# A change to a kernel

A Trainium2 kernel in raw Bass. Each change is traced through the code before it is run; then its result is given, and at the end why.

## The inputs

From the reference program:

~~~python
D_MODEL = 1024
BATCH = 1
SEQ = 512
DEPTH = 1
HEAD_DIM = 64
N_FOX_HEADS = 8
N_DIL_HEADS = 8
FOX_WIDTH = N_FOX_HEADS * HEAD_DIM
DIL_WIDTH = N_DIL_HEADS * HEAD_DIM
MIX_WIDTH = FOX_WIDTH + DIL_WIDTH
IN_WIDTH = 3 * FOX_WIDTH + N_FOX_HEADS + 3 * DIL_WIDTH
DILATION_PATTERNS = ((128, 1), (512, 4), (2048, 16))
Q_BLOCK = 128
RMS_EPS = 1e-6
NEG_INF = -1e30
PEER_HEADS = 8
PEER_NKEYS = 128
PEER_EXPERTS = PEER_NKEYS * PEER_NKEYS
PEER_TOPK = 16
PEER_QDIM = 256
PEER_HALF = PEER_QDIM // 2
PEER_CHUNK = 128
N_RET_HEADS = 8
RET_HEAD_DIM = D_MODEL // N_RET_HEADS
RET_WIDTH = N_RET_HEADS * RET_HEAD_DIM
RET_CHUNK = 128
ROPE_BASE = 10000.0
CONV_WIDTH = D_MODEL
CONV_GROUPS = 8
CONV_K = 3
FFN_HIDDEN = -(-8 * D_MODEL // (3 * 256)) * 256
EPS = 1e-6
N_MOD = 6
IN_SPLITS = [RET_WIDTH, RET_WIDTH, RET_WIDTH, RET_WIDTH,
             CONV_WIDTH, CONV_WIDTH, CONV_WIDTH,
             D_MODEL, D_MODEL]
IN_COLS = sum(IN_SPLITS)
_drawn_inputs = setup_inputs
def setup_inputs(seed=0):
    out = dict(first_inputs(seed))
    for name, value in second_inputs(seed + 1).items():
        if name != "x":
            out[name + "_2"] = value
    return out
def setup_inputs(seed=0):
    import zlib
    import numpy as np
    out = dict(_drawn_inputs(seed))
    spreads = {}
    factors = {'b_forget': 23.696,
     'ada_b_2': 3.128,
     'norm_mix_g_2': 8.0,
     'ret_w_out_2': 2.751,
     'norm_ffn_g_2': 64.0,
     'final_norm_g_2': 7.828}
    for name, (base, spread) in spreads.items():
        noise = np.random.default_rng([zlib.crc32(name.encode()), seed]).standard_normal(out[name].shape)
        drawn = base * np.exp(spread * noise) if base else spread * noise
        out[name] = __import__('jax').numpy.asarray(drawn.astype(out[name].dtype))
    for name, factor in factors.items():
        out[name] = (out[name] * factor).astype(out[name].dtype)
    return out
~~~

## The kernel

This version passes the check below. Parts that the changes do not touch are left out, as marked.

~~~python
from contextlib import ExitStack
import numpy as np
import concourse.bass as bass
from concourse import mybir
F32 = mybir.dt.float32
F32R = mybir.dt.float32r
BF16 = mybir.dt.bfloat16
F16 = mybir.dt.float16
I32 = mybir.dt.int32
U32 = mybir.dt.uint32
ALU = mybir.AluOpType
ACT = mybir.ActivationFunctionType
AX = mybir.AxisListType
T = 512
ND = 384
FAR = 1e30
LOWEST = -3.0e38
EPS = 1e-6
GATE_SCALE = 16384.0
NRAW = 6
LATE = 12
NW = 4
U_QKV, U_OUT, U_WQ, U_U, U_V, U_RET = 1, 25, 33, 49, 177, 305
# ... lines 24 to 40 left out
    def wait_ge(self, sem, value):
        if self.past.get(sem.num, 0) < value:
            self.past[sem.num] = value
            self.e.wait_ge(sem, value)
# ... lines 45 to 50 left out
class Feed:
    def __init__(self):
        self.load, self.high, self.low, self.unit, self.done = 0, 0, 0, 0, 0
# ... lines 54 to 64 left out
    def low_to(self, n):
        while self.low < min(n, UNITS) and self.room(self.low):
            yield from self.high_to(self.low + 1)
            yield ("low", self.low)
            yield from self.load_to(self.low + NRAW)
            self.low += 1
# ... lines 71 to 73 left out
    def next_unit(self):
        i = self.unit
        self.unit += 1
        yield from self.high_to(i + NW)
        yield from self.low_to(i + NW - 1)
# ... lines 79 to 119 left out
def timeline():
    feed, side, spare = Feed(), Beside(), Beside()
# ... lines 122 to 135 left out
        feed.done = us[-1] + 1
    def rms_add(r, k, half=None):
# ... lines 138 to 174 left out
        feed.unit = us[-1] + 1
        for half, together in ((0, us), (1, us if r < 4 else us[:2]), (1, () if r < 4 else us[2:])):
# ... lines 177 to 184 left out
        feed.done = us[-1] + 1
# ... lines 186 to 217 left out
    feed.done = 2
# ... lines 219 to 261 left out
        at = {}
# ... lines 263 to 317 left out
    feed.done = U_OUT + 3
# ... lines 319 to 324 left out
    feed.done = U_OUT + 4
# ... lines 326 to 337 left out
    dot = dots()
# ... lines 339 to 410 left out
    def background():
        yield from routes
        yield from spare.rest()
        yield ("mod_end", 0)
# ... lines 415 to 417 left out
        yield ("gate_turn", 0)
        yield 3.0
        more, due, dots_due = iter(()), 0.0, 0.0
        for n in range(98):
            if n in (0, 32):
                more, due = route_more(n // 32 + 1), 0.0
            if n in (30, 62):
                for piece in more:
                    yield piece
                yield ("gate_turn", n // 32 + 1)
            if n % 2 and n > 2:
                yield ("grid", n - 3)
                yield ("grid", n - 2)
# ... lines 431 to 433 left out
            if 0 <= n - 1 < 96:
                yield ("weigh", n - 1)
# ... lines 436 to 448 left out
    for i in range(128):
# ... lines 450 to 453 left out
        if i == 0:
            yield ("key", 15)
            yield ("token", 14)
            yield ("token", 15)
# ... lines 458 to 460 left out
        yield ("hidden", i)
        if i in (1, 2):
            yield ("rows", i - 1)
        if i == 126:
            yield from activate(0)
            yield from activate(1)
            yield ("active_low", 0)
    def prepare():
        yield ("angle",)
        yield 8
        for s in range(2):
            for part in range(3):
# ... lines 473 to 478 stand in the diff
                yield ("gather_v", s + 5)
            if s < LATE:
                yield ("dot_late", s)
            else:
                yield ("axpy", s - LATE)
            if s == LATE - 1:
                yield ("dots_end", 1)
# ... lines 486 to 489 left out
    yield from activate(2)
    yield ("active_low", 1)
    side.start(axpys())
    for i in range(124):
        yield from feed.next_unit()
        for d in range(8):
            yield ("tile", U_V + i, d)
            if d == 7:
                feed.done = U_V + i + 1
            if i > 3:
                yield from side.tick()
        yield from activate(i + 3)
# ... lines 502 to 527 stand in the diff
    yield ("warm", 6, 0)
    for half in range(2):
        yield ("root", 4, half)
# ... lines 531 to 533 left out
    def project(h):
        u = U_RET + 4 * h
        if h == 0:
            yield from in_halves([u, u + 1, u + 2], 4, 2)
            yield ("rope", h, 0)
            yield ("r_copy", h)
            yield ("rope", h, 1)
            yield ("rope_low", h, 0)
            yield ("rope_low", h, 1)
            yield from group(u + 3)
        else:
            yield from group(u)
            yield ("rope", h, 0)
            yield ("rope_low", h, 0)
            yield from group(u + 1)
            yield ("rope", h, 1)
            yield ("rope_low", h, 1)
# ... lines 551 to 553 left out
        yield ("r_turn", h)
# ... lines 555 to 639 left out
    for m in range(7):
        for k in range(NF):
            if n % 8 == 0:
                yield from feed.next_unit()
            yield ("down", m, k, U_DOWN + n // 8, n % 8, None)
            if n % 8 == 7:
                feed.done = U_DOWN + n // 8 + 1
# ... lines 647 to 650 left out
    yield ("table", 1)
    for half in range(2):
        for k in range(NF):
            if half == 0 and (n + k) % 8 == 0:
                yield from feed.next_unit()
# ... lines 656 to 669 left out
def activate(i):
    if i % 4 == 0 and i // 4 + 1 < 32:
        yield ("fetch", i // 4 + 1)
    yield ("activate", i)
def build_program(nc, x, wts, ut, vt, skt, small, cst, dmat, augd, pos, adat, crow, un, out):
    ctx = ExitStack()
    with ctx:
        base = -(-nc.sbuf_base // 64) * 64
        F = 106
        def sem(name):
            return ctx.enter_context(nc.semaphore(name))
        def at(name, kb, shape, dt):
            return nc.alloc_sbuf_tensor_at(name, shape, dt, offset=base + int(kb * 1024))
# ... lines 683 to 690 left out
        ones = at("ones", 57, [128, 128], F32)
        sm = at("sm", 57.75, [128, 121], F32)
        eps = at("eps", 58.25, [128, 1], F32)
# ... lines 694 to 699 stand in the diff
        SI = at("SI", 59, [128, 128], U32)
        HS = at("HS", 59.5, [128, 128], F32)
        XH = at("XH", 60, [128, 8, T], F32R)
        XL = at("XL", 76, [128, 8, T], F32R)
        TB = [at(f"T{i}", 92 + 2 * i, [128, T], F32) for i in range(7)]
        P = [ctx.enter_context(nc.psum_tensor(f"P{i}", [128, T], F32)) for i in range(8)]
        G1, G2, GF, GM, GN, GE = (sm[:, 8 * i:8 * i + 8] for i in range(6))
        ADB, CW, BF = sm[:, 48:96], sm[:, 96:120], sm[0:8, 120:121]
        SH_M, GT_M, SH_F, GT_F = mod[:, 0:8], mod[:, 16:24], mod[:, 24:32], mod[:, 40:48]
        XIN = at("XIN", F, [128, 8, T], F32)
        XG = at("XG", F + 16, [128, 8, T], F32R)
        XGL = [at(f"XGL{i}", F + (32, 34, 44, 46, 80, 82, 84, 86)[i], [128, T], F32R) for i in range(8)]
# ... lines 712 to 721 left out
        MH = at("MH", F + 16, [128, 8, T], F32R)
        ML = at("ML", F + 32, [128, 8, T], F32R)
        QK = [[at(f"QK{g}{i}", F + 48 + 16 * g + 4 * i, [128, 2, T], F32R) for i in range(4)] for g in range(2)]
        VV = [[at(f"VV{g}{i}", F + 80 + 4 * g + 2 * i, [128, 4, 128], F32R) for i in range(2)] for g in range(2)]
        hT = at("hT", F, [128, 8, T], F32)
        adr = nc.dram_tensor("adram", [2, 8, T], F32, kind="Internal").ap()
        cd = nc.dram_tensor("cdram", [2, 8, T], F32, kind="Internal").ap()
# ... lines 729 to 753 left out
        GTL = [at(f"GTL{i}", F + (82.25, 79)[i], [128, 128], F32) for i in range(2)]
# ... lines 755 to 757 left out
        HID = [at(f"HID{i}", F + 84.75 + 3 * i, [128, 2, ND], F32) for i in range(2)]
        XT = at("XT", F + 90.75, [128, 1024], F32)
        CAN = at("CAN", F + 75, [128, 8, 80], F32)
# ... lines 761 to 773 stand in the diff
        SIN = at("SIN", F + 92, [128, T], F32)
        PI = at("PI", F + 84, [128, T], I32)
        VR = [[at(f"VR{i}{j}", F + 16 + 4 * i + 2 * j, [128, 4, 128], F32R) for j in range(2)] for i in range(2)]
# ... lines 777 to 779 left out
        RH = at("RH", F + 32, [128, 8, T], F32R)
        RL = at("RL", F + 48, [128, 8, T], F32R)
        QR = [[at(f"QR{i}{j}", F + 64 + 8 * i + 2 * j, [128, T], F32R) for j in range(4)] for i in range(2)]
# ... lines 783 to 790 left out
        CH = at("CH", F + 64, [128, 8, T], F32R)
        CL = at("CL", F + 80, [128, 8, T], F32R)
# ... lines 793 to 816 left out
        d_grid = [sem(f"d_grid{i}") for i in range(2)]
        d_gi = [sem(f"d_gi{i}") for i in range(2)]
# ... lines 819 to 821 left out
        s_const, s_sq, s_sum, s_ones = sem("s_const"), sem("s_sq"), sem("s_sum"), sem("s_ones")
# ... lines 823 to 839 left out
        s_oml = sem("s_oml")
        s_hot, s_om, s_grid, s_gs, s_gelu = sem("s_hot"), sem("s_om"), sem("s_grid"), sem("s_gs"), sem("s_gelu")
        s_act, s_ah, s_al = sem("s_act"), sem("s_ah"), sem("s_al")
# ... lines 843 to 848 stand in the diff
        s_ones2, s_root1, s_r1 = sem("s_onesr"), sem("s_root1"), sem("s_r1")
        s_rope, s_qrh, s_qrl, s_rcopy = sem("s_rope"), sem("s_qrh"), sem("s_qrl"), sem("s_rcopy")
        s_rt, s_rcen, s_vrh, s_vrl, s_silu = sem("s_rt"), sem("s_rcen"), sem("s_vrh"), sem("s_vrl"), sem("s_silu")
# ... lines 852 to 868 left out
                return (2, 3, 6)[j]
            return 6 if (g, j) == (1, 2) else (3 * g + j) % 2
        def square_slot(k):
# ... lines 872 to 879 stand in the diff
        nth_root = (1, 2, 4, 5, 3)
        root_of = (0, 1, 4, 2)
        nth_row = (0, 8, 16, 32)
# ... lines 883 to 925 left out
        def wait_room(port, i):
            if apart(i):
                port.wait_ge(s_used, (U_OUT + 2, U_V + 4, U_MIX)[apart(i)[0]])
# ... lines 929 to 934 left out
        def _(e):
# ... lines 936 to 948 left out
            def load(i):
# ... lines 950 to 953 left out
                elif i < U_V:
                    src = ut[i - U_U]
                elif i < U_RET:
                    src = vt[i - U_V]
# ... lines 958 to 984 left out
            def again():
                s.wait_ge(s_val, 15)
                for j in range(4):
                    s.wait_ge(d_x[j], 16)
                    e.dma_start(hT[:, 2 * j:2 * j + 2, :], xt[:, 2 * j:2 * j + 2, :]).then_inc(d_x[j], 16)
# ... lines 990 to 993 left out
            def hidden(i):
# ... lines 995 to 1001 left out
            def grid(n):
                if n % 4 == 3:
                    g = n // 4
# ... lines 1005 to 1011 stand in the diff
                if g % 2 == 0:
# ... lines 1013 to 1020 stand in the diff
            def angle():
                s.wait_ge(s_used, U_V)
                s.wait_ge(d_hid[0], 16 * 32)
                s.wait_ge(d_hid[1], 16 * 32)
                e.dma_start(PI[:, :], pos.partition_broadcast(128)).then_inc(d_sk, 16)
            def mod_load(n):
# ... lines 1027 to 1042 left out
            def r_turn(h):
# ... lines 1044 to 1048 left out
            def stored(q, half):
# ... lines 1050 to 1054 left out
                e.dma_start(ot[:, w, cols(half)], hT[:, w, cols(half)]).then_inc(d_x[2 * q + half], 16)
# ... lines 1056 to 1058 left out
            work = {f.__name__: f for f in (
                begin, begin_more, begin_rest, load, slopes, positions, forget, again, subkeys, hidden, grid, fetch,
                angle, mod_load, r_turn, stored, store_end)}
# ... lines 1062 to 1065 left out
        def _(e):
            p = Port(e)
            def product(bank, u, c, H, L, start, stop):
                wh, wl = wh_of(u), wl_of(u)
                w = slice(c * 128, c * 128 + 128)
                e.matmul(bank, wh[:, w], H, start=start, stop=False)
                e.matmul(bank, wh[:, w], L, start=False, stop=False)
                return e.matmul(bank, wl[:, w], H, start=False, stop=stop)
# ... lines 1074 to 1161 left out
            def gate_bank(u):
                m, j = divmod(u - U_GATE, 4)
                kind = (0, 2, 1, 3)[j] if m == 7 else j
                if m == 0:
                    p.wait_ge(*((s_cv, 7), (s_cc, 7), (s_cv, 8), (s_cc, 8))[kind])
                elif m == 1:
                    p.wait_ge(*((s_cu, 8), (s_cu, 7), (s_cc, 1), (s_cu, 1))[kind])
                else:
                    p.wait_ge((s_ga, s_ma, s_gb, s_mb)[kind], m - 1)
# ... lines 1171 to 1185 left out
            def tile(u, k):
                if k == 0 or U_OUT <= u < U_OUT + 4:
                    p.wait_ge(low_sem(u), LOW_COUNT[u])
                H, L, last = XH[:, k, :], XL[:, k, :], 7
                first = k == 0
                if u < 4:
                    bank = qkv_bank(u)
                    H, L = XG[:, k, :], XGL[k][:, :]
# ... lines 1194 to 1197 left out
                elif u < U_WQ:
                    bank = out_bank(u)
                    H, L = MH[:, k, :], ML[:, k, :]
# ... lines 1201 to 1206 left out
                elif u < U_V:
                    bank = u_bank(u)
                    H, L = H[:, 0:ND], L[:, 0:ND]
# ... lines 1210 to 1223 left out
                elif u < U_MIX:
                    bank, kind = gate_bank(u)
                    if kind == 1:
                        H, L = RH[:, k, :], RL[:, k, :]
                        p.wait_ge(s_rl, k + 1)
                    elif kind == 3:
                        H, L = CH[:, k, :], CL[:, k, :]
# ... lines 1231 to 1241 left out
            def tile_half(u, k, half):
# ... lines 1243 to 1245 left out
                H, L = XH[:, k, w], XL[:, k, w]
                if u < U_WQ:
                    bank = out_bank(u)
                    H, L = MH[:, k, w], ML[:, k, w]
# ... lines 1250 to 1271 left out
            def ones_(r, j, half):
                p.wait_ge(s_const, 1)
                w = cols(half)
                done = s_half_p if half == 0 else s_ones
                bank = P[ones_bank[r]]
                if j == 0:
# ... lines 1278 to 1286 left out
                    e.matmul(bank[:, w], ones[:, :], square_slot(0)[:, w], start=True, stop=False).then_inc(done, 1)
                else:
                    wait_square(p, r, 7, half)
                    e.matmul(bank[:, w], ones[:, :], square_slot(7)[:, w], start=False, stop=True).then_inc(done, 1)
            def v_turn(g, t):
                p.wait_ge(s_vcopy, g + 1)
                p.wait_ge(s_const, 2)
# ... lines 1294 to 1347 left out
            def token(hp):
# ... lines 1349 to 1356 left out
            def rows(half):
                p.wait_ge(s_sc, 16 + half)
                p.wait_ge(s_qpl, 16 + half)
                for i, part in ((6, XH), (7, XL)):
# ... lines 1361 to 1366 left out
            def gate_turn(tb):
# ... lines 1368 to 1376 left out
            def grid(n):
# ... lines 1378 to 1393 left out
            def warm(n, bank):
                p.wait_ge(s_const, 1)
# ... lines 1396 to 1398 left out
                    e.matmul(P[bank][:, 0:128], ones[:, :], ones[:, :], start=True, stop=True)
            def ones2(half):
                w = cols(half)
# ... lines 1402 to 1415 stand in the diff
                p.wait_ge(s_rcopy, h + 1)
                if h:
# ... lines 1418 to 1451 left out
            def down(m, k, u, c, half):
# ... lines 1453 to 1464 left out
                H, L = ffn_part(k)
                t = product(P[bank][:, w], u, c, H[:, w], L[:, w], k == 0, k == NF - 1)
# ... lines 1467 to 1473 left out
            work = {f.__name__: f for f in (
                tile, tile_half, v_turn, scores, turn, values, key, token, rows, rows_turn, gate_turn, grid, warm, ones2, first_ones,
                r_turn, r_scores, r_values, r_root, down)}
# ... lines 1477 to 1481 left out
        def _(e):
# ... lines 1483 to 1487 left out
            def tt(dst, a, b, op):
                return e.tensor_tensor(dst, a, b, op)
            def stt(dst, a, scalar, b, op0, op1):
                return e.scalar_tensor_tensor(out=dst, in0=a, scalar=scalar, in1=b, op0=op0, op1=op1)
            def constants():
                e.memset(ones[:, :], 1.0)
                e.memset(eps[:, :], EPS)
                e.memset(eps2[:, :], EPS * EPS).then_inc(s_const, 1)
# ... lines 1496 to 1525 left out
                e.reciprocal(RR[r][:, w], RT[r][:, w]).then_inc(s_half_v if half == 0 else s_factor, 1)
            def norm(n, k, half):
# ... lines 1528 to 1540 stand in the diff
                stt(t, src[:, k, w], gain[:, k:k + 1], factor[:, w], ALU.mult,
                    ALU.mult).then_inc(s_half_v if half == 0 else s_t, 1)
            def norm_low(n, k, half):
                w = cols(half)
                if half == 0:
                    v.wait_ge(s_half_a, half_a["norm", n, k, 0])
# ... lines 1547 to 1553 stand in the diff
                    shift = (SH_M, SH_F)[n - 2]
                    stt(XL[:, k, w], t, shift[:, k:k + 1], H, ALU.add, ALU.subtract).then_inc(done, 1)
            def masks():
# ... lines 1557 to 1559 left out
                e.tensor_copy(invf[:, :], CS[:, 1792:1793]).then_inc(s_const, 1)
# ... lines 1561 to 1590 left out
            def qk_split(g, j):
                q = QK[g % 2]
                bank = P[qkv_home(g, j)]
                for half in range(2):
                    src = bank[64 * half:64 * half + 64, :]
                    H, L = q[2 * j][0:64, half, :], q[2 * j + 1][0:64, half, :]
                    v.wait_ge(s_qkh, 4 * g + 2 * j + half + 1)
                    if j == 0:
                        stt(L, src, -0.125, H.bitcast(F32), ALU.mult, ALU.subtract).then_inc(s_qkl, 1)
                    else:
                        tt(L, src, H.bitcast(F32), ALU.subtract).then_inc(s_qkl, 1)
            def v_turn(g, t):
                src = P[4 + t % 2][:, :].rearrange("p (b c) -> p b c", b=4)
                H, L = VV[g % 2]
                v.wait_ge(s_vh, g + 1)
                tt(L[:, :, :], src, H[:, :, :].bitcast(F32), ALU.subtract).then_inc(s_tr[t % 2], 1)
            def soft(n, g, h, qb):
# ... lines 1608 to 1610 left out
                v.wait_ge(s_const, 3 if dilated(g) else 4)
# ... lines 1612 to 1615 left out
            def normal(n, g, h, qb):
# ... lines 1617 to 1620 left out
                if dilated(g):
                    v.wait_ge(s_const, 4)
                    step(e.tensor_tensor_reduce(out=p_[:, 0:kw], in0=p_[:, 0:kw], in1=CNT[:, (3 - qb) * 128:T],
                                                scale=1.0, scalar=0.0, op0=ALU.mult, op1=ALU.add,
# ... lines 1625 to 1639 left out
            def values(g, h, t, tv):
                rows = slice(64 * h, 64 * h + 64)
# ... lines 1642 to 1644 left out
            def mixed(m, half):
# ... lines 1646 to 1651 left out
                tt(hT[:, m, w], P[m % 4][:, w], hT[:, m, w], ALU.add).then_inc(s_half_v if half == 0 else s_h, 1)
# ... lines 1653 to 1694 left out
            def gate(tb):
# ... lines 1696 to 1746 left out
            def rows(half):
# ... lines 1748 to 1750 left out
            def sparse_index():
# ... lines 1752 to 1755 left out
            def dot(n):
# ... lines 1757 to 1761 left out
            def dot_late(r):
                b, n = GV[r % 6], 128 - LATE + r
                v.wait_ge(d_row[r % 6], 16 * row_count_v(r))
                e.tensor_tensor_reduce(out=b[:, :], in0=b[:, :], in1=XT[:, :], scale=1.0, scalar=0.0, op0=ALU.mult,
                                       op1=ALU.add, accum_out=HS[:, n:n + 1]).then_inc(s_rows, 1)
            def dots_end(part):
# ... lines 1768 to 1770 left out
            def axpy(n):
# ... lines 1772 to 1778 left out
            def gate_turn(tb):
# ... lines 1780 to 1803 left out
            def weigh(n):
# ... lines 1805 to 1811 left out
            def activate_(i):
# ... lines 1813 to 1817 left out
                v.wait_ge(d_gi[n % 2], 16 * (n // 2 + 1))
                v.wait_ge(d_hi[g % 2], 16 * (g // 2 + 1))
                tt(t.rearrange("p (g t) -> p g t", g=24), HI[g % 2][:, j, :].rearrange("p (g t) -> p g t", g=24),
                   GI[n % 2][:, :, o:o + 16], ALU.mult).then_inc(s_act, 1)
            def active_low(i):
                t = TB[2 + i % 3][:, 0:ND]
                v.wait_ge(s_ah, i + 1)
# ... lines 1825 to 1835 stand in the diff
                own()
                if part == 0:
                    step(e.tensor_scalar(qn[:, :], ang[:, :], float(1.0 / (2 * np.pi)), shift, ALU.mult,
# ... lines 1839 to 1843 left out
                elif part == 1:
                    step(stt(dst[:, :], qn[:, :], -6.28125, ang[:, :], ALU.mult, ALU.add).then_inc(s_v, 1))
                    own()
                    step(stt(dst[:, :], qn[:, :], -float(np.float32(0.0019350051879882812)), dst[:, :], ALU.mult,
                             ALU.add).then_inc(s_v, 1))
                else:
                    step(stt(dst[:, :], qn[:, :], -float(rest), dst[:, :], ALU.mult, ALU.add).then_inc(s_v, 1))
                    own()
                    if shift:
                        step(e.tensor_scalar(dst[:, :], dst[:, :], float(np.pi / 2), None, ALU.add).then_inc(s_v, 1))
                        own()
                    e.tensor_scalar(dst[:, :], dst[:, :], float(np.float32(3.1415925)), float(np.float32(-3.1415925)),
                                    ALU.min, ALU.max).then_inc(s_arg, 1)
            def rotation_end():
# ... lines 1858 to 1860 left out
            def mod_part(n):
                if n >= NM:
# ... lines 1863 to 1867 left out
                    e.tensor_tensor_reduce(out=a[:, :], in0=a[:, :], in1=cb[:, 512 * half:512 * half + 512], scale=1.0,
                                           scalar=0.0, op0=ALU.mult, op1=ALU.add,
                                           accum_out=MP[:, at_:at_ + 1]).then_inc(s_msum, 1)
            def mod_end(i):
# ... lines 1872 to 1881 left out
                if i == 0:
                    own()
                    step(tt(gmod[:, g], gmod[:, g], GF, ALU.mult).then_inc(s_v, 1))
                last["gmod", i] = step.n
            def second(d):
                v.wait_ge(s_y, d + 1)
                tt(hT[:, d, :], P[d][:, :], hT[:, d, :], ALU.add).then_inc(s_h, 1)
            def sum2(i, k):
                acc = square_slot2(i, 0)
                v.wait_ge(s_sq2[i], k + 1)
                if k > 1:
                    v.wait_ge(s_sum2[i], k - 1)
                tt(acc[:, :], acc[:, :], square_slot2(i, k)[:, :], ALU.add).then_inc(s_sum2[i], 1)
            def first_norm(half):
# ... lines 1896 to 1898 left out
            def rope(h, j):
# ... lines 1900 to 1913 left out
            def rope_low(h, j):
                v.wait_ge(s_qrh, 2 * h + j + 1)
                H, L = QR[h % 2][2 * j], QR[h % 2][2 * j + 1]
                tt(L[:, :], RU[j][:, :], H[:, :].bitcast(F32), ALU.subtract).then_inc(s_qrl, 1)
            def r_turn(h):
# ... lines 1919 to 1929 left out
                H, L = VR[h % 2]
                v.wait_ge(s_vrh, h + 1)
                tt(L[:, :, :], u4, H[:, :, :].bitcast(F32), ALU.subtract).then_inc(s_vrl, 1)
# ... lines 1933 to 1946 left out
            def r_first(k):
                v.wait_ge(s_r1, 2)
                step(stt(hT[:, k, :], hT[:, k, :], GF[:, k:k + 1], R1[:, :], ALU.mult, ALU.mult).then_inc(s_v, 1))
# ... lines 1950 to 2003 left out
            def merged(m):
                v.wait_ge(s_xh, 24 + m + 1)
                v.wait_ge(s_mg, m + 1)
                tt(XL[:, m, :], MG[:, m, :], XH[:, m, :].bitcast(F32), ALU.subtract).then_inc(s_xl, 1)
            def remixed(m, half):
# ... lines 2009 to 2015 left out
                stt(hT[:, m, w], P[m % 4][:, w], GT_M[:, m:m + 1], hT[:, m, w], ALU.mult,
                    ALU.add).then_inc(s_half_v if half == 0 else s_h, 1)
            def ffn_up(m):
                g = TB[m % 5]
                H, L = ffn_part(m)
# ... lines 2021 to 2024 left out
                tt(L, g[:, :], H.bitcast(F32), ALU.subtract).then_inc(s_fl, 1)
            def added(m, half):
# ... lines 2027 to 2035 left out
                stt(hT[:, m, w], P[bank][:, w], GT_F[:, m:m + 1], hT[:, m, w], ALU.mult,
                    ALU.add).then_inc(s_half_v if half == 0 else s_h, 1)
            def stored(q, half):
# ... lines 2039 to 2041 left out
                rows = hT[:, 4 * q:4 * q + 4, w]
                tt(rows, rows, RR[3][:, w].unsqueeze(1).to_broadcast([128, 4, T // 2]),
                   ALU.mult).then_inc(s_half_v if half == 0 else s_h, 1)
# ... lines 2045 to 2051 stand in the diff
            for name, *a in timeline():
                if name in work:
                    work[name](*a)
        @block.scalar
        def _(e):
            c = Port(e)
            def copy(dst, src):
                return e.activation(dst, src, ACT.Copy)
            def high(i):
                c.wait_ge(d_w[i % NRAW], 16 * (i // NRAW + 1))
                wait_room(c, i)
                copy(wh_of(i)[:, :], RAW[i % NRAW][:, :]).then_inc(s_high, 1)
            def gained(k):
                c.wait_ge(d_x[k // 2], 16)
                c.wait_ge(d_small, 16)
                e.activation(XG[:, k, :], XIN[:, k, :], ACT.Copy, scale=G1[:, k:k + 1]).then_inc(s_xg, 1)
            def near():
                c.wait_ge(d_masks, 16)
                c.wait_ge(s_t, 8)
                copy(MDB[:, :], CS[:, 768:1280]).then_inc(s_const, 1)
            def counts():
                copy(CNT[:, :], CS[:, 256:768])
                copy(MCB[:, :], CS[:, 1280:1792]).then_inc(s_const, 1)
            def square(r, k, half):
# ... lines 2076 to 2084 left out
                src = XIN if r == 0 else hT
                e.activation(square_slot(k)[:, w], src[:, k, w], ACT.Square).then_inc(s_half_a if half == 0 else s_sq, 1)
            def root(r, half):
# ... lines 2088 to 2091 left out
                else:
# ... lines 2093 to 2096 left out
                    src, least = P[ones_bank[r]], eps
                c.wait_ge(s_const, 1)
                e.activation(RT[r][:, w], src[:, w], ACT.Sqrt, bias=least[:, 0:1],
                             scale=1.0 / 1024).then_inc(s_half_a if half == 0 else s_root, 1)
            def gain(k, half):
# ... lines 2102 to 2106 left out
                e.activation(hT[:, k, w], hT[:, k, w], ACT.Copy, scale=GE[:, k:k + 1]).then_inc(s_gain, 1)
            def table(n):
                c.wait_ge(s_const, 1)
                e.activation(early[:, n:n + 1], eps[:, 0:1], ACT.Sqrt)
            def norm(n, k, half):
# ... lines 2112 to 2115 left out
                    c.wait_ge(s_t, 8 * n + k + 1)
                done = s_half_a if half == 0 else s_xh
                if n == 0:
# ... lines 2119 to 2128 stand in the diff
                    e.activation(CA[1][:, :], CA[1][:, :], ACT.Exp).then_inc(s_fox_a, 1)
                    c.wait_ge(s_fox_a, 1)
                    e.activation(CA[2][:, :], CA[1][:, :], ACT.Ln, bias=1.0).then_inc(s_fox_a, 1)
                elif part == 1:
                    c.wait_ge(s_fox_v, 6)
                    copy(CR[0][:, :], CA[0][:, :]).then_inc(s_fox_a, 1)
            def qk_split(g, j):
# ... lines 2136 to 2142 left out
                else:
                    c.wait_ge(s_const, 2)
                for half in range(2):
                    H, src = QK[g % 2][2 * j][0:64, half, :], bank[64 * half:64 * half + 64, :]
                    if j == 0:
                        e.activation(H, src, ACT.Copy, scale=-0.125).then_inc(s_qkh, 1)
                    else:
                        copy(H, src).then_inc(s_qkh, 1)
            def v_copy(g):
# ... lines 2152 to 2157 left out
                copy(TB[6 - g % 2][:, :], P[qkv_home(g, 2)][:, :]).then_inc(s_vcopy, 1)
            def v_turn(g, t):
# ... lines 2160 to 2162 left out
                copy(VV[g % 2][0][:, :, :], P[4 + t % 2][:, :].rearrange("p (b c) -> p b c", b=4)).then_inc(s_vh, 1)
            def soft(n, g, h, qb):
# ... lines 2165 to 2169 left out
                dst, src = TB[n % 5][:, 0:kw], score_bank(n)[:, 0:kw]
                if dilated(g):
                    e.activation(dst, src, ACT.Exp, bias=st[:, j:j + 1], scale=-1.0).then_inc(s_exp, 1)
                else:
                    e.activation(dst, src, ACT.Exp, bias=st[:, j:j + 1], scale=-1.0,
                                 accum_out=st[:, j + 2:j + 3]).then_inc(s_exp, 1)
            def turn(n, g, h, qb, t):
# ... lines 2177 to 2183 left out
                copy(turned(PTH, n // 4, qb), src).then_inc(s_pth, 1)
            def values(g, h, t, tv):
                rows = slice(64 * h, 64 * h + 64)
                c.wait_ge(s_val, 2 * g + h + 1)
                copy(MH[rows, place(g), :], P[6][rows, :]).then_inc(s_mh, 1)
            def subkeys(i):
                c.wait_ge(d_sk, 16)
                w = slice(1024 * i, 1024 * i + 1024)
                copy(SKH[:, w], SKR[:, w]).then_inc(s_skh, 1)
            def query(hp):
# ... lines 2194 to 2196 left out
                copy(QPH[hp % 2][:, :], P[hp % 4][:, :]).then_inc(s_qph, 1)
            def key(hp):
# ... lines 2199 to 2201 left out
                copy(TB[hp % 2][:, :], P[4 + hp % 2][:, :]).then_inc(s_keyc, 1)
            def token(hp):
# ... lines 2204 to 2209 left out
            def rows(half):
                c.wait_ge(s_tok, 17 + half)
                copy(XT[:, 512 * half:512 * half + 512], P[6][:, :]).then_inc(s_sc, 1)
            def dots_end(part):
# ... lines 2214 to 2216 left out
            def gate(tb):
# ... lines 2218 to 2220 left out
            def gate_turn(tb):
                c.wait_ge(s_gt, tb + 1)
                copy(IT[:, 32 * tb:32 * tb + 32, :, :].rearrange("p n a t -> p a n t"),
                     P[4][:, 0:256].rearrange("p (a n t) -> p a n t", a=2, t=4)).then_inc(s_it, 1)
            def weigh(n):
# ... lines 2226 to 2229 left out
                for j in range(4):
                    r, o = divmod(j, 2)
                    at_ = 4 * (n % 32) + j
                    t = e.activation(OM[n % 2][:, 1, r, :, o], OE[n % 3][:, 0, r, :, o], ACT.Copy,
                                     scale=GTL[n // 32 % 2][:, at_:at_ + 1])
                t.then_inc(s_oml, 1)
            def grid(n):
# ... lines 2237 to 2239 left out
                if g >= 2:
                    c.wait_ge(d_grid[g % 2], 16 * (g // 2))
                e.activation(GS[g % 2][:, :, o:o + 4].rearrange("p i t -> p t i"),
                             P[6 + n % 2][:, :].rearrange("p (t i) -> p t i", t=4), ACT.Copy,
                             scale=1.0 / GATE_SCALE).then_inc(s_gs, 1)
            def hidden(i):
# ... lines 2246 to 2252 left out
            def activate_(i):
# ... lines 2254 to 2257 left out
                elif i >= 4:
                    c.wait_ge(s_used, U_V + i - 3)
                copy(AH[i % 4][:, :], TB[2 + i % 3][:, 0:ND]).then_inc(s_ah, 1)
            def mod_load(n):
# ... lines 2262 to 2265 left out
            def mod_part(n):
# ... lines 2267 to 2272 left out
            def rotation(i, part):
                if part == 2:
                    dst = (SIN, COS)[i]
                    c.wait_ge(s_arg, i + 1)
                    e.activation(dst[:, :], dst[:, :], ACT.Sin).then_inc(s_sin, 1)
            def square2(i, k):
                c.wait_ge(s_h, 8 + k + 1)
                if k > 2:
                    c.wait_ge(s_sum2[i], k - 2)
                dst = square_slot2(i, k)[:, :]
# ... lines 2283 to 2289 stand in the diff
            def rope(h, j):
                c.wait_ge(s_rope, 2 * h + j + 1)
                if h >= 2:
                    c.wait_ge(s_rsc, 4 * (h - 1))
                copy(QR[h % 2][2 * j][:, :], RU[j][:, :]).then_inc(s_qrh, 1)
            def r_copy(h):
# ... lines 2296 to 2298 left out
                copy(TB[0][:, :], P[ret_home(h, 2)][:, :]).then_inc(s_rcopy, 1)
            def r_turn(h):
# ... lines 2301 to 2303 left out
                copy(VR[h % 2][0][:, :, :], TB[1][:, :].rearrange("p (b c) -> p b c", b=4)).then_inc(s_vrh, 1)
# ... lines 2305 to 2308 left out
            def r_decay(h, kb):
# ... lines 2310 to 2313 left out
                copy(SRH[:, offs[kb]:offs[kb + 1]], TB[5 + n % 2][:, 0:T - 128 * kb]).then_inc(s_srh, 1)
            def r_values(h):
# ... lines 2316 to 2318 left out
                e.activation(RSQ[:, :], P[4][:, :], ACT.Square).then_inc(s_rsq, 1)
            def r_root(h):
# ... lines 2321 to 2323 left out
                e.activation(RQ[:, :], P[5][:, :], ACT.Sqrt, bias=eps[:, 0:1], scale=1.0 / 128).then_inc(s_rroot, 1)
            def r_end(h):
                c.wait_ge(s_ry, h + 1)
                copy(RH[:, h, :], TB[2 + h % 2][:, :]).then_inc(s_rh, 1)
            def conv_c(m):
# ... lines 2329 to 2331 left out
                copy(TB[m % 2][:, :], P[conv_banks(m)[1]][:, :]).then_inc(s_cc, 1)
            def conv_begin():
                c.wait_ge(s_rones, 8)
            def conv(m):
                c.wait_ge(s_cv, m + 1)
                copy(CH[:, m, :], TB[m % 2][:, :]).then_inc(s_ch, 1)
# ... lines 2338 to 2347 left out
            def merged(m):
                c.wait_ge(s_mg, m + 1)
                c.wait_ge(s_used, U_GATE + 30)
                copy(XH[:, m, :], MG[:, m, :]).then_inc(s_xh, 1)
# ... lines 2352 to 2355 left out
                e.activation(TB[m % 5][:, :], P[2 * (m % 2)][:, :], ACT.Silu).then_inc(s_fs, 1)
            def ffn_up(m):
                c.wait_ge(s_fu, m + 1)
# ... lines 2359 to 2365 stand in the diff
            for name, *a in timeline():
                if name in work:
                    work[name](*a)
        @block.gpsimd
        def _(e):
# ... lines 2371 to 2398 left out
            def mod_part(n):
# ... lines 2400 to 2418 left out
            def gather_v(n):
                g.wait_ge(s_used, U_V)
                g.wait_ge(s_rows, rows_done(n - 6) if n > 5 else 130 - LATE)
                table, s = (un, 128 - LATE + n) if n < LATE else (vt.rearrange("a b d -> (a b) d"), n - LATE)
                e.indirect_dma_start(GV[n % 6][:, :], None, table, bass.IndirectOffsetOnAxis(
# ... lines 2424 to 2511 left out
~~~

## The check

Each version is built for the chip and then run in the instruction-level simulator with its race detector on. The run must end, and the outputs must be finite and agree with the reference within bounds. A version can fail by a data race, a semaphore race, a deadlock, NaN or inf, wrong values, a read of memory that it has not written, or a refusal by the build. The simulator fills memory that was never written with NaN and refuses most reads of bytes that still belong to an earlier tile.

## Change 1, to the kernel above

~~~diff
--- before.py
+++ after.py
@@ -473,6 +473,8 @@
                 yield ("rotation", s, part)
                 yield 8
         yield ("rotation_end",)
+        yield 8
+        yield ("both_gains",)
     def axpys():
         for s in range(LATE + 128):
             if s + 5 < LATE + 128:
@@ -502,26 +504,31 @@
         yield ("active_low", i + 2)
         if i == 123:
             yield ("active_low", 126)
-            yield from activate(127)
-            yield ("active_low", 127)
     yield from side.rest()
-    for i in range(124, 128):
+    yield from feed.next_unit()
+    yield from feed.low_to(U_V + 128)
+    yield from activate(127)
+    yield ("active_low", 127)
+    for i in range(3):
         yield from feed.next_unit()
+    for i in range(124, 127):
+        yield ("tile", U_V + i, 0)
     for d in range(8):
-        for i in range(124, 128):
-            yield ("tile", U_V + i, d)
+        if d < 7:
+            for i in range(124, 127):
+                yield ("tile", U_V + i, d + 1)
+        yield ("tile", U_V + 127, d)
         yield ("rows_turn", d)
         yield ("second", d)
-        for s in range(2):
+        for s in (1, 0):
             yield ("square2", s, d)
         if d > 1:
-            for s in range(2):
+            for s in (1, 0):
                 yield ("sum2", s, d - 1)
         if d == 0:
-            yield ("table", 0)
             yield from feed.low_to(U_RET + 3)
     feed.done = U_RET
-    yield ("warm", 9, 0)
+    yield ("warm", 7, 0)
     yield ("ones2", 0)
     yield ("ones2", 1)
     yield ("first_ones",)
@@ -694,6 +701,7 @@
         eps2 = at("eps2", 58.3125, [128, 1], F32)
         early = at("early", 58.34375, [128, 4], F32)
         mod = at("mod", 58.375, [128, 48], F32)
+        gboth = at("gboth", 57.5, [128, 8], F32)
         gmod = at("gmod", 58.5625, [128, 16], F32)
         st = at("st", 58.625, [128, 64], F32)
         invf = at("invf", 58.875, [128, 1], F32)
@@ -761,13 +769,12 @@
         OE = [at(f"OE{i}", F + (60, 62, 98.75)[i], [128, 2, 2, 128, 2], F16) for i in range(3)]
         OM = [at(f"OM{i}", 96 + 2 * i, [128, 2, 2, 128, 2], F16) for i in range(2)]
         GS = [at(f"GS{i}", F + 16 + 8 * i, [128, 128, 16], F32) for i in range(2)]
-        dg = nc.dram_tensor("gdram", [24, 128, 128, 16], F32, kind="Internal").ap()
+        dg = nc.dram_tensor("gdram", [16, 128, 24, 128], F32, kind="Internal").ap()
         dh = nc.dram_tensor("hdram", [32, 128, 4, ND], F32, kind="Internal").ap()
         GI = [at(f"GI{i}", F + (16, 49)[i], [128, 24, 128], F32) for i in range(2)]
         HI = [at(f"HI{i}", F + 28 + 6 * i, [128, 4, ND], F32) for i in range(2)]
         AH = [at(f"AH{i}", F + (40, 41.5, 43, 86)[i], [128, ND], F32R) for i in range(4)]
         AL = [at(f"AL{i}", F + (44.5, 46, 47.5, 87.5)[i], [128, ND], F32R) for i in range(4)]
-        ones_eps = at("ones_eps", F + 69, [128, 128], F32)
         SUM = at("SUM", F + 70, [128, 1024], F32)
         GV = [at(f"GV{i}", 60 + 4 * i, [128, 1024], F32) for i in range(6)]
         COS = at("COS", F + 90, [128, T], F32)
@@ -843,6 +850,7 @@
         s_arg, s_sin = sem("s_arg"), sem("s_sin")
         s_csil, s_mprod, s_msum = sem("s_csil"), sem("s_mprod"), sem("s_msum")
         s_rows = sem("s_rows")
+        s_both = sem("s_both")
         s_y = sem("s_y")
         s_sq2 = [sem(f"s_sqr{i}") for i in range(2)]
         s_sum2 = [sem(f"s_sumr{i}") for i in range(2)]
@@ -872,8 +880,8 @@
             return TB[0] if k == 0 else TB[4] if k == 7 else TB[1 + (k - 1) % 3]
         def square_slot2(s, k):
             return ((TB[0], TB[4])[s] if k == 0 else ((TB[2], TB[1]), (TB[5], TB[3]))[s][k % 2])
-        def norm_slot(k):
-            return TB[1 + k % 3]
+        def norm_slot(k, n=0):
+            return TB[(2, 3, 1)[k % 3] if n == 2 else 1 + k % 3]
         def ret_home(h, j):
             return (0, 1, 7, 5)[j] if h == 0 else (0, 1, 6)[(4 * (h - 1) + j) % 3]
         ones_bank = (0, 4, 4, 4)
@@ -1005,7 +1013,8 @@
                     s.wait_ge(s_gs, n + 1)
                     if g >= 2:
                         s.wait_ge(d_grid[g % 2], 16 * (g // 2))
-                    e.dma_start(dg[g], GS[g % 2][:, :, :]).then_inc(d_grid[g % 2], 16)
+                    e.dma_start(dg[:, :, g, :].rearrange("j p x -> p j x"), GS[g % 2][:, :, :].rearrange(
+                        "p (j i) t -> p j (i t)", j=16)).then_inc(d_grid[g % 2], 16)
             def fetch(g):
                 if g >= 2:
                     s.wait_ge(s_act, 4 * (g - 1))
@@ -1013,8 +1022,7 @@
                     s.wait_ge(d_grid[0], 16 * 12)
                     s.wait_ge(d_grid[1], 16 * 12)
                     n = g // 2
-                    e.dma_start(GI[n % 2][:, :, :], dg[:, :, 8 * n:8 * n + 8, :].rearrange(
-                        "g p i t -> p g (i t)")).then_inc(d_gi[n % 2], 16)
+                    e.dma_start(GI[n % 2][:, :, :], dg[n]).then_inc(d_gi[n % 2], 16)
                 s.wait_ge(d_hid[0], 16 * (g + 1))
                 s.wait_ge(d_hid[1], 16 * (g + 1))
                 e.dma_start(HI[g % 2][:, :, :], dh[g]).then_inc(d_hi[g % 2], 16)
@@ -1402,14 +1410,12 @@
                 p.wait_ge(s_h, 10 + half)
                 p.wait_ge(s_sum2[1], 6)
                 e.matmul(P[1 + half][:, w], ones[:, :], TB[4][:, w], start=True, stop=False)
-                p.wait_ge(s_sum2[0], 6)
-                e.matmul(P[1 + half][:, w], ones_eps[:, :], TB[0][:, w], start=False, stop=False)
-                p.wait_ge(s_sq2[0], 8)
-                e.matmul(P[1 + half][:, w], ones_eps[:, :], square_slot2(0, 7)[:, w], start=False, stop=False)
                 p.wait_ge(s_sq2[1], 8)
                 e.matmul(P[1 + half][:, w], ones[:, :], square_slot2(1, 7)[:, w], start=False, stop=True).then_inc(s_ones2, 1)
             def first_ones():
                 p.wait_ge(s_h, 15)
+                p.wait_ge(s_sum2[0], 6)
+                p.wait_ge(s_sq2[0], 8)
                 e.matmul(P[6][:, :], ones[:, :], TB[0][:, :], start=True, stop=False)
                 e.matmul(P[6][:, :], ones[:, :], square_slot2(0, 7)[:, :], start=False, stop=True).then_inc(s_ones2, 1)
             def r_turn(h):
@@ -1528,13 +1534,13 @@
                 w = cols(half)
                 src = XIN if n == 0 else hT
                 gain = (G1, G2, gmod[:, 0:8], gmod[:, 8:16])[n]
-                t = norm_slot(k)[:, w]
+                t = norm_slot(k, n)[:, w]
                 v.wait_ge(d_small, 16)
                 factor = RR[root_of[n]]
                 wait_factor(v, root_of[n], half)
                 if n >= 2:
                     v.wait_ge(s_v, last["gmod", n - 2])
-                if n == 2:
+                if n == 2 and k == 2:
                     v.wait_ge(s_ones2, 3)
                 if k >= 3:
                     wait_xl(v, n, k - 3, half)
@@ -1547,7 +1553,7 @@
                 else:
                     v.wait_ge(s_xh, 8 * (0, 1, 2, 4)[n] + k + 1)
                 done = s_half_v if half == 0 else s_xl
-                t, H = norm_slot(k)[:, w], XH[:, k, w].bitcast(F32)
+                t, H = norm_slot(k, n)[:, w], XH[:, k, w].bitcast(F32)
                 if n < 2:
                     tt(XL[:, k, w], t, H, ALU.subtract).then_inc(done, 1)
                 else:
@@ -1825,11 +1831,12 @@
                 tt(AL[i % 4][:, :], t, AH[i % 4][:, :].bitcast(F32), ALU.subtract).then_inc(s_al, 1)
             ang, qn = TB[5], TB[6]
             def angle():
-                e.memset(ones_eps[:, :], EPS)
                 v.wait_ge(d_sk, 32)
                 step(e.tensor_copy(ang[:, :], PI[:, :]).then_inc(s_v, 1))
                 own()
                 step(e.tensor_scalar(ang[:, :], ang[:, :], invf[:, 0:1], None, ALU.mult).then_inc(s_v, 1))
+            def both_gains():
+                tt(gboth[:, :], GF, GF, ALU.mult).then_inc(s_both, 1)
             def rotation(i, part):
                 dst, shift = ((SIN, 0.0), (COS, 0.25))[i]
                 rest = 2 * np.pi - 6.28125 - 0.0019350051879882812
@@ -2045,7 +2052,7 @@
             work = {f.__name__: f for f in (
                 constants, slopes, gained, low, root, norm, norm_low, masks, forget, scaled, qk_split, v_copy, v_turn, soft, normal, turn_low,
                 values, mixed, subkeys, query, top, places, candidates, pair, gate, chosen, index, gate_turn, iotas, hot, weigh, angle,
-                rotation, rotation_end, mod_part, mod_end, rows, sparse_index, active_low, dot, dot_late, dots_end, axpy, second, sum2, first_norm, rope, rope_low, r_turn,
+                rotation, rotation_end, both_gains, mod_part, mod_end, rows, sparse_index, active_low, dot, dot_late, dots_end, axpy, second, sum2, first_norm, rope, rope_low, r_turn,
                 r_decay, r_low, r_first, r_values, r_factor, r_end, conv_begin, conv, merge_a, merge_b, merged, remixed,
                 ffn_up, added, stored)}
             work |= {"sum": sum_, "activate": activate_}
@@ -2119,10 +2126,10 @@
                     c.wait_ge(d_ad[0], 16)
                     c.wait_ge(d_ad[1], 16)
                 if n < 2:
-                    copy(XH[:, k, w], norm_slot(k)[:, w]).then_inc(done, 1)
+                    copy(XH[:, k, w], norm_slot(k, n)[:, w]).then_inc(done, 1)
                 else:
                     shift = (SH_M, SH_F)[n - 2]
-                    e.activation(XH[:, k, w], norm_slot(k)[:, w], ACT.Identity, bias=shift[:, k:k + 1]).then_inc(done, 1)
+                    e.activation(XH[:, k, w], norm_slot(k, n)[:, w], ACT.Identity, bias=shift[:, k:k + 1]).then_inc(done, 1)
             def forget(part):
                 if part == 0:
                     c.wait_ge(s_fox_v, 3)
@@ -2283,7 +2290,12 @@
                 if i == 0:
                     e.activation(dst, hT[:, k, :], ACT.Square).then_inc(s_sq2[0], 1)
                 else:
-                    e.activation(dst, hT[:, k, :], ACT.Square, scale=GF[:, k:k + 1]).then_inc(s_sq2[1], 1)
+                    c.wait_ge(s_both, 2)
+                    e.activation(dst, hT[:, k, :], ACT.Square, scale=gboth[:, k:k + 1]).then_inc(s_sq2[1], 1)
+            def both_gains():
+                c.wait_ge(s_both, 1)
+                c.wait_ge(s_const, 1)
+                e.activation(gboth[:, :], gboth[:, :], ACT.Sqrt, bias=eps[:, 0:1]).then_inc(s_both, 1)
             def first_root():
                 c.wait_ge(s_ones2, 3)
                 e.activation(R1[:, :], P[6][:, :], ACT.Sqrt, bias=eps[:, 0:1], scale=1.0 / 1024).then_inc(s_root1, 1)
@@ -2359,7 +2371,7 @@
                 copy(ffn_part(m)[0], TB[m % 5][:, :]).then_inc(s_fh, 1)
             work = {f.__name__: f for f in (
                 high, gained, near, counts, square, root, gain, table, norm, forget, qk_split, v_copy, v_turn, soft, turn, values, subkeys, query, key,
-                token, gate, gate_turn, weigh, grid, hidden, rows, dots_end, mod_load, mod_part, rotation, square2,
+                token, gate, gate_turn, weigh, grid, hidden, rows, dots_end, mod_load, mod_part, rotation, square2, both_gains,
                 first_root, rope, r_copy, r_turn, r_decay, r_values, r_root, r_end, conv_c, conv_begin, conv, gate_a,
                 gate_b, merged, ffn_gate, ffn_up)}
             work["activate"] = activate_
~~~

### Trace

1. Hunks in order.
- `prepare` gains `("both_gains",)` at its end.
- The V tail changes: `activate(127)` and `active_low 127` move after `side.rest()`, one `next_unit` and `low_to(U_V + 128)`. Tiles 124 to 126 run one d ahead of tile 127. The `square2`/`sum2` order becomes 1 then 0. `("table", 0)` goes, and warm drops from 9 to 7.
- `gboth` is new at 57.5 KB, and `ones_eps` (F+69) goes with its memset.
- `dg` becomes [16,128,24,128], with its store and its fetch.
- `s_both` is new.
- `norm_slot(k, n)` rotates TB2, TB3, TB1 for n = 2, and the `s_ones2` 3 wait moves to k == 2.
- `ones2` loses two matmuls and two waits. `first_ones` gains those waits.
- `both_gains` exists on vector and scalar, and `square2(1, k)` scales by `gboth`.

2. Does the new scale compute the same value? Before, P[1+half] held sum(GF²h²) + EPS·sum(h²). Now the Square's scale is s = sqrt(GF²+EPS), so each square is (GF²+EPS)h², and the ones matmul gives the same sum. Vector writes `GF*GF`, and scalar applies `ACT.Sqrt, bias=eps[:, 0:1]` to it. The sign of GF is lost only inside a square. The values agree up to rounding.

3. `s_both`: vector raises it to 1. Scalar executes `c.wait_ge(s_both, 1)`, then its Sqrt raises it to 2, and `square2` waits for 2. Scalar's increment cannot come before vector's, because scalar waits for 1 first, so neither threshold can be met by the wrong increment. The wait for 2 also covers the same-engine read after write of `gboth`. GF lies in `sm`, and vector's early `norm` calls already passed `v.wait_ge(d_small, 16)`. `eps` is covered by `s_const` 1. Both functions are entered in their engines' `work` tables.

4. `gboth` bytes: `ones` runs from 57 KB for 512 bytes, to 57.5. `gboth` takes 32 bytes, to 57.53125, and `sm` starts at 57.75. No printed neighbour touches it. Lines 683 to 690 are left out, so another tenant of that gap cannot be excluded from the print. The operands are SBUF fp32 of shape [128,8] with a [128,1] bias, legal on both engines.

5. `dg` by hand. Store g: the source is `p (j i) t -> p j (i t)` with j=16, i=8, so shape [128,16,128]. The destination `dg[:, :, g, :]` permuted to p j x has shape [128,16,128]. Element (p, j, 16i+t) is GS[p, 8j+i, t]. Fetch n reads dg[n][p, g, x] = GS_g[p, 8n+i, t], which is what the old slice `8n:8n+8` gave. For n = 0, 7 and 15 the shape is [128,24,128], as GI. The dimension split is inside a partition's row, and dim 0 stays the partition.

6. Do two stores in flight overlap in DRAM? Store 0 and store 1 write different g planes, interleaved at 512-byte runs but disjoint in bytes. Fetch still waits for `d_grid[0]` and `d_grid[1]` at 192, twelve stores each. All data has landed before any read.

7. Tail tiles on PE. First come tiles 124, 125, 126 at d=0. Iteration 0 then issues the same three at d=1 and tile 127 at d=0, followed by `rows_turn 0` and `second 0`. In iteration 7 only tile 127 at d=7 is left. Each bank P[d] still receives 124, 125, 126, 127 and then rows_turn. While vector reads P[d] after `s_y` d+1, PE writes P[d+2] and P[d+1], which are different banks. Unit ends come in the order 124, 125, 126, 127, so the `s_used` order holds.

8. Can the delayed `activate(127)` hang? Scalar waits for `s_used` at U_V + 124, met by the end of tile 123 at d=7, which PE issues without activation 127. The highs and lows placed before it reach at most unit U_V+127, whose slot is freed by `feed.done = U_V + 124`. PE needs activation 127 only at tile 127. No fetch is due, since 127 % 4 is 3. Slot 127 is TB[2+1] = TB3. `square2(1, 1)` overwrites TB3 only after `s_h` 10, which vector raises after `active_low(127)`. The order closes without a cycle.

9. `square2`/`sum2` order. For i=1, k=3, scalar waits for `s_sum2[1]` 1, raised by `sum2(1, 1)` in iteration 2. For k=7 it waits for 5, raised in iteration 6. For i=0 the counts are the same. Both totals reach 6 sums and 8 squares.

10. `ones2` reads TB4 and slot (1,7) = TB3, after `s_sum2[1]` 6 and `s_sq2[1]` 8. `first_ones` reads TB0 and slot (0,7) = TB1, and has received `s_sum2[0]` 6 and `s_sq2[0]` 8. The banks are free: `s_h` 10+half for P1 and P2, 15 for P6.

11. The narrowed wait in `norm(2, ...)`. k=0 writes TB2 and k=1 writes TB3, both possibly while `first_ones` still runs. `first_ones` touches only TB0 and TB1. TB3 was read by `ones2`. The factor is RR[4], which comes from `root(4, half)` out of P[1+half], hence after that half of `ones2`. TB1 is first written at k=2, behind `v.wait_ge(s_ones2, 3)`.

12. TB2 needs more care. Its last reader is `sum2(0, 6)`, now the last sum, and `ones2` no longer waits for it. Does vector know that it is done? The reciprocal that makes RR[4] is issued on vector after `sum2(0, 6)`, and `wait_factor` holds norm for that factor. The Trainium skill describes the VectorE queue as strict FIFO, so the reciprocal's increment comes behind that sum. The bodies of `root` and `wait_factor` are partly left out, but the factor has to be read after it exists.

13. Later trips: k=3 uses TB2, k=5 TB1, k=7 TB3, each three after its last use, so `wait_xl(..., k - 3)` still matches. `norm`, `norm_low` and scalar `norm` all pass n. For n = 0, 1 and 3 the slots are unchanged.

14. Removed pieces: `table(0)` wrote only an `early` column, and the Trainium skill says a load is placed before each activation that needs one. No printed reader of `ones_eps` is left. Fewer warm matmuls change only P[0] traffic.

15. Weighing. No certain fault was found. The riskiest new access is the write of TB2 and TB3 by `norm(2, 0)` and `norm(2, 1)` before `s_ones2` 3, closed by `wait_factor(v, root_of[n], half)` together with `if n == 2 and k == 2`. What remains is an unseen tenant at 57.5 KB or unseen waits in `tile`. The forecast is that the version passes.

Verdict before the run: it passes the check (chance of passing: 84 in 100).

### Result

The version passed the check. It also gave the right result on a Trainium2 chip.

## Why change 1 passed

A near version deadlocked:

~~~text
DeadlockException: Deadlock detected!
simulate(): machine quiescent with 43 timeline(s) still parked — deadlock:
  core 0 I-11927: parked on SemWait { wait: SyncWait { sync_type: semaphore, id: 204, ant_name: Some("s_al"), wait_mode: sem_ge_imm, wait_value: Some(124), wait_reg: None }, receive_overhead_ns: 29 }
  core 0 I-11944: 
~~~

From that version to this one:

~~~diff
--- before.py
+++ after.py
@@ -2053,5 +2053,5 @@
                 constants, slopes, gained, low, root, norm, norm_low, masks, forget, scaled, qk_split, v_copy, v_turn, soft, normal, turn_low,
                 values, mixed, subkeys, query, top, places, candidates, pair, gate, chosen, index, gate_turn, iotas, hot, weigh, angle,
-                rotation, rotation_end, mod_part, mod_end, rows, sparse_index, active_low, dot, dot_late, dots_end, axpy, second, sum2, first_norm, rope, rope_low, r_turn,
+                rotation, rotation_end, both_gains, mod_part, mod_end, rows, sparse_index, active_low, dot, dot_late, dots_end, axpy, second, sum2, first_norm, rope, rope_low, r_turn,
                 r_decay, r_low, r_first, r_values, r_factor, r_end, conv_begin, conv, merge_a, merge_b, merged, remixed,
                 ffn_up, added, stored)}
~~~

The easiest break is the new handshake on `s_both`. Scalar's `both_gains` waits for 1, and only vector's `tt(gboth[:, :], GF, GF, ALU.mult).then_inc(s_both, 1)` supplies it. Each engine walks `timeline()` and runs a name only `if name in work`, so an unregistered function is skipped without an error. Here `both_gains` stands in both tuples: vector raises 1, scalar takes the root in place and raises 2, and `square2` waits for 2. That rule comes from the code.

The near version differs only in vector's tuple, where `both_gains` is missing. Nothing then raises `s_both` to 1, and scalar parks at its first wait. Its later `activate` calls stop, so `s_ah` stops, vector's `active_low` waits on it, and `s_al` falls short. The message shows I-11927 parked on `s_al` at 124, a count that only `active_low(123)` completes; likely this is TensorE ahead of the tiles of unit `U_V + 123`. The message does not name the scalar wait in the part printed.

The other reordered risk, vector writing TB1 under `first_ones`, is held by `if n == 2 and k == 2` before the wait for `s_ones2` 3.

The trace in hindsight. Step 3 decided the case: it paired vector's increment with scalar's wait and recorded that both functions are in their `work` tables, which is exactly the line that the near version lacks. Steps 8 to 12 closed the tail order, and their counts recompute: 6 sums, 8 squares, slot TB3 for activation 127. Step 4 left the gap at 57.5 KB open because lines are missing, and step 12 leaned on `wait_factor`, of which only the calls are printed, not the body. The pass shows no fault from either in the simulator, and the chip's output was right too.

To carry over. When a change adds a named step to a shared timeline that each engine filters with `if name in work`, check that every engine whose increment another engine awaits lists that name; a missing entry is skipped silently and can show up as a deadlock reported on a different semaphore.
